# A change to a kernel

A Trainium2 kernel in raw Bass for eight cores. Each change is traced through the code before it is run; then its result is given, and at the end why.

## The inputs

From the reference program:

~~~python
D_MODEL = 1024
BATCH = 32
SEQ = 2048
DEPTH = 2
GRID_W = 64
CTX_LEN = 256
W_CONV = D_MODEL
W_LRU = D_MODEL
W_EVEN = W_CONV + W_LRU
N_LRU_HEADS = 8
LRU_HEAD_DIM = W_LRU // N_LRU_HEADS
CONV_WIDTH = 31
CONV_PAD = (15, 15)
SHORT_CONV_WIDTH = 4
SHORT_CONV_PAD = (2, 1)
LRU_C = 8.0
W_POOL = 2 * D_MODEL
POOL_WINDOWS = (2, 4, 8, 16)
N_POOL_GROUPS = len(POOL_WINDOWS)
POOL_GROUP_DIM = W_POOL // N_POOL_GROUPS
N_EVEN = (DEPTH + 1) // 2
N_ODD = DEPTH // 2
RMS_EPS = 1e-6
LN_EPS = 1e-5
def setup_inputs(seed: int = 0) -> dict:
    key = jax.random.key(seed)
    ks = jax.random.split(key, 32)
    f32 = jnp.float32
    def nrm(k, shape, s):
        return s * jax.random.normal(k, shape, f32)
    ua = jax.random.uniform(ks[20], (N_EVEN, 2, W_LRU), f32, 0.9, 0.999)
    pa = ua ** (1.0 / LRU_C)
    lam = jnp.log(pa) - jnp.log1p(-pa)
    return {
        "x": nrm(ks[0], (BATCH, SEQ, D_MODEL), 1.0),
        "c": nrm(ks[1], (BATCH, D_MODEL), 1.0),
        "ctx": nrm(ks[2], (BATCH, CTX_LEN, D_MODEL), 1.0),
        "c_ctx": nrm(ks[3], (D_MODEL,), 1.0),
        "norm_g": 1.0 + nrm(ks[4], (DEPTH, D_MODEL), 0.1),
        "mod_w": nrm(ks[5], (DEPTH, D_MODEL, 3 * D_MODEL), 0.5 * D_MODEL ** -0.5),
        "mod_b": nrm(ks[6], (DEPTH, 3 * D_MODEL), 0.02),
        "ev_w_in": nrm(ks[7], (N_EVEN, D_MODEL, 3 * W_CONV + 2 * W_LRU), D_MODEL ** -0.5),
        "ev_conv_w": nrm(ks[8], (N_EVEN, CONV_WIDTH, W_CONV), CONV_WIDTH ** -0.5),
        "ev_conv_b": nrm(ks[9], (N_EVEN, W_CONV), 0.02),
        "ev_ln_g": 1.0 + nrm(ks[10], (N_EVEN, W_CONV), 0.1),
        "ev_ln_b": nrm(ks[11], (N_EVEN, W_CONV), 0.02),
        "ev_sconv_w": nrm(ks[12], (N_EVEN, SHORT_CONV_WIDTH, W_LRU), SHORT_CONV_WIDTH ** -0.5),
        "ev_sconv_b": nrm(ks[13], (N_EVEN, W_LRU), 0.02),
        "ev_w_r": nrm(ks[14], (N_EVEN, 2, N_LRU_HEADS, LRU_HEAD_DIM, LRU_HEAD_DIM), LRU_HEAD_DIM ** -0.5),
        "ev_b_r": nrm(ks[15], (N_EVEN, 2, W_LRU), 0.02),
        "ev_w_i": nrm(ks[16], (N_EVEN, 2, N_LRU_HEADS, LRU_HEAD_DIM, LRU_HEAD_DIM), LRU_HEAD_DIM ** -0.5),
        "ev_b_i": nrm(ks[17], (N_EVEN, 2, W_LRU), 0.02),
        "ev_lam": lam,
        "ev_w_out": nrm(ks[18], (N_EVEN, W_EVEN, D_MODEL), W_EVEN ** -0.5),
        "od_w_in": nrm(ks[21], (N_ODD, D_MODEL, 2 * W_POOL), D_MODEL ** -0.5),
        "od_w_grp": nrm(ks[22], (N_ODD, N_POOL_GROUPS, POOL_GROUP_DIM, POOL_GROUP_DIM), POOL_GROUP_DIM ** -0.5),
        "od_scale": 1.0 + nrm(ks[23], (N_ODD, W_POOL), 0.1),
        "od_w_out": nrm(ks[24], (N_ODD, W_POOL, D_MODEL), W_POOL ** -0.5),
        "final_g": 1.0 + nrm(ks[25], (D_MODEL,), 0.1),
    }
~~~

## The kernel

This version passes the check below. Parts that the changes do not touch are left out, as marked.

~~~python
import math
import numpy as np
import concourse.bass as bass
import concourse.mybir as mybir
from concourse.bass_utils import run_bass_kernel_spmd
F32 = mybir.dt.float32
BF16 = mybir.dt.bfloat16
AF = mybir.ActivationFunctionType
ALU = mybir.AluOpType
NB = 4
T = 2048
D = 1024
CTX = 256
NT = 4
RMS_EPS = 1e-6
# ... lines 16 to 24 stand in the diff
        self.complete = name in counts
        self.known = counts.setdefault(name, {})
        self.by = by
        self.n = 0
    def up(self, *event):
        self.n += self.by
        self.known[event] = self.n
        return self.sem, self.by
# ... lines 33 to 35 left out
class Banks:
# ... lines 37 to 40 left out
    def fill(self, group, emptied_by, *event):
        b = self.n % 8
        self.n += 1
        self.where[group] = b
        was, self.emptied[b] = self.emptied[b], (emptied_by, event)
        return self.tensor[:, b * 512:(b + 1) * 512], None if was is None else was[0][was[1]]
# ... lines 47 to 49 left out
def build_program(counts, where):
    nc = bass.Bass("TRN2", target_bir_lowering=False)
    dt_in = lambda name, shape: nc.dram_tensor(name, shape, F32, kind="ExternalInput").ap()
    x_d = dt_in("x", [NB, T, D])
    ctx_d = dt_in("ctx", [NB * CTX, D])
    prm_d = dt_in("prm", [NROW, D])
# ... lines 56 to 72 stand in the diff
    tot = 0
    for n_, s_ in sizes:
# ... lines 75 to 77 left out
    def fv(name, n, o=0):
        return arena[:, off[name] + o: off[name] + o + n]
# ... lines 80 to 93 stand in the diff
    gwf = [fv("gw", 256, i * 256).bitcast(BF16).rearrange("p (g m) -> p g m", g=4) for i in range(2)]
    sdiag = fv("sdiag", 512).bitcast(BF16).rearrange("p (s k m) -> p s k m", s=2, k=4)
    prmT = fv("prmT", 8 * NROW).rearrange("p (k r) -> p k r", k=8)
    modT = fv("modT", 240).rearrange("p (l m b) -> p l m b", l=2, m=24)
    gsT = fv("gsT", 80).rearrange("p (l k b) -> p l k b", l=2, k=8)
# ... lines 99 to 105 left out
    ident, identb = fv("ident", 128), fv("identb", 64).bitcast(BF16)
    ones_bf = fv("ones", 64).bitcast(BF16)
    pool = fv("pool", 256).bitcast(BF16).rearrange("p (g t) -> p g t", g=4)
    xbpb = fv("xbpb", 1032).bitcast(BF16)
    HSb = [scr[3], scr[0]]
    u_f, B4, B5, B6, B1 = scr[1], scr[2], scr[3], scr[4], scr[0]
    psall = nc.alloc_psum_tensor("psall", [128, 8 * 512], F32)
    ps = Banks(psall, where)
# ... lines 114 to 119 stand in the diff
    xs = [fv("ubf", 1024), fv("xbpb", 1024), fv("cw2", 1024), fv("gw", 1024)]
    nbf = [fv("scr", 512, 4 * 2048 + i * 512).bitcast(BF16) for i in range(4)]
    groups = [("c", 0), ("c", 1)] + [("x", b, t) for b in range(NB) for t in range(NT)] + [("1", t) for t in range(4 * NB)]
    before = {g: groups[i - 1] if i else None for i, g in enumerate(groups)}
# ... lines 124 to 140 left out
    for bi in range(NB):
# ... lines 142 to 153 left out
    def lview(i):
        return fv("R1", 1024, 4096 + (i % 4) * 1024).bitcast(BF16).rearrange("p (a b) -> p a b", a=8)
    sig = lambda name, by=1: Signal(nc, name, counts, by)
    mm = sig("matmuls_done")
# ... lines 158 to 163 stand in the diff
    xr_in = [sig("residual_loaded%d" % i, 16) for i in range(4)]
    x1_out = [sig("x1_stored%d" % i, 16) for i in range(2)]
    out_st = [sig("output_stored%d" % i, 16) for i in range(4)]
# ... lines 167 to 176 left out
    cz_ok, csd_ok, sd_ok, cx_ok, cu_ok, cub_ok = (sig(n) for n in (
        "ctx_pad_zeroed", "ctx_short_taps_done", "short_taps_done", "ctx_xb_done", "ctx_u_done", "ctx_u_bf_done"))
# ... lines 179 to 186 stand in the diff
        "conv_gate_tanh", "conv_in_done", "conv_done", "scans_added", "gb_tanh", "gb_silu", "yb_done"))
    ysq_ok, mean_ok, m2_ok, var_ok, veps_ok, lstd_ok, lrs_ok, nb_ok = (sig(n) for n in (
        "ln_squares", "ln_mean", "ln_mean_sq", "ln_var", "ln_var_eps", "ln_std", "ln_rstd", "ln_shift"))
    ga_ok, l1_ok, l2_ok, ls_ok, ya_ok = (sig(n) for n in ("ga_silu", "ln_scaled", "ln_shifted", "ln_silu", "ya_done"))
# ... lines 191 to 198 left out
    def ctx_views(j):
        s_ = fv("R2" if j % 2 == 0 else "R4", 4 * T)
# ... lines 201 to 206 left out
    RSv = lambda t: scr[0][:, (t % 2) * 512:(t % 2 + 1) * 512]
    NBv = lambda t: scr[0][:, 1024 + (t % 2) * 512:1024 + (t % 2 + 1) * 512]
    sq2 = [scr[2][:, i * 256:(i + 1) * 256].bitcast(BF16) for i in range(2)]
    m2 = scr[2][:, 512:1024]
    tA = [scr[3][:, 0:512], scr[3][:, 512:1024]]
    tB = [scr[3][:, 1024:1536], scr[3][:, 1536:2048]]
# ... lines 213 to 224 left out
        for kc in range(8):
# ... lines 226 to 242 left out
        for bi in range(NB):
# ... lines 244 to 247 left out
        o, free = ps.fill(("mod", l, blk), mod_ok, l, 2 * blk + 1)
# ... lines 249 to 257 left out
        for kc in range(8):
# ... lines 259 to 338 left out
    def te_conv_in(bi, j, t):
# ... lines 340 to 344 left out
        for kind, wv, done in (("va", wA, cv_ok), ("vg", wB, sg_ok)):
            o, free = ps.fill((kind, bi, j, t), done, bi, j, t)
            P.wait_ge(*free)
            for kc in range(8):
# ... lines 349 to 363 stand in the diff
        for j in range(8):
# ... lines 365 to 379 stand in the diff
            for t in range(NT):
                o, free = ps.fill(("gb", bi, j, t), gbs_ok, bi, j, t)
# ... lines 382 to 386 left out
            if bi == 0 and j < 4:
# ... lines 388 to 407 stand in the diff
            for kc in range(8):
                ins = P.matmul(out=o, lhsT=wview("ga", bi, j // 2)[:, kc, (j % 2) * 128:(j % 2 + 1) * 128],
                               rhs=H0v[:, kc, tsl(t)], start=(kc == 0), stop=(kc == 7))
            ins.then_inc(*mm.up("ga", bi, t, j))
    def te_gate_rows(l, b):
        for h in range(2):
            o, free = ps.fill(("gbc", l, b, h), gbc_ok, l, b, h)
            P.wait_ge(*free)
            for q in range(4):
                ins = P.transpose(out=o[:, q * 128:(q + 1) * 128], in_=bc_ap(modT[:, l, 16 + 4 * h + q, b:b + 1], 128),
                                  identity=ident)
            ins.then_inc(*mm.up("gbc", l, b, h))
    def te_out0_tile(bi, n):
        for h in range(2):
            o, free = ps.fill(("out", bi, n, h), res_ok, 0, bi, n, h)
            P.wait_ge(*free)
            for k in range(16):
                kk = (k + 8) % 16
                if n == 0 and h == 0 and kk % 2 == 0:
                    P.wait_ge(*wo0_in[kk // 2][bi])
                if n == 0 and k == 0:
# ... lines 429 to 435 stand in the diff
    def te_out0(bi):
# ... lines 437 to 446 stand in the diff
                if t == 3 and q == 0:
# ... lines 448 to 509 left out
        for kc in range(8):
# ... lines 511 to 513 left out
        A.activation(out=t5a, in_=prmT[:, :, 0:5], func=AF.Tanh, scale=0.5).then_inc(*tnh_ok.up("c"))
        lam = prmT[:, :, R_LAM:R_LAM + 2]
        A.activation(out=tv(0), in_=lam, func=AF.Abs).then_inc(*lca.up("abs"))
        A.wait_ge(*lca["abs"])
        A.activation(out=tv(0), in_=tv(0), func=AF.Exp, scale=-1.0).then_inc(*lca.up("exp"))
# ... lines 519 to 534 left out
        for bi in range(NB):
# ... lines 536 to 538 left out
    def sc_squares(key):
# ... lines 540 to 551 left out
        A.activation(out=std[p], in_=ssq[p], func=AF.Sqrt, scale=1.0 / D, bias=epsr).then_inc(*std_ok.up(*key))
    def sc_modulate(key):
        l, b = modulation(key)
        for kc in range(8):
            if key == ("1", 0) and kc == 0:
                A.wait_ge(*ya_ok[NB - 1, 3, 7])
                A.wait_ge(*gs_ok[1, 7])
            elif key == ("1", 1) and kc == 0:
# ... lines 560 to 567 stand in the diff
    def sc_ctx_head(j):
        u = ctx_views(j)[0]
        if j >= 2:
            A.wait_ge(*hctx_ok[j - 2, 1])
        else:
            A.wait_ge(*cz_ok["all"])
# ... lines 574 to 577 left out
        for h in range(2):
            A.wait_ge(*mm["csc", j, h])
            A.activation(out=u[:, tsl(h)], in_=ps["csc", j, h], func=AF.Identity,
                         bias=prmT[:, j, R_SB:R_SB + 1]).then_inc(*cu_ok.up(j, h))
    def sc_ctx_fronts(j):
        u, ubc, TRc, Ec, HSc = ctx_views(j)
        for d in range(2):
            for gi, dst in ((0, TRc[d]), (1, HSc[d])):
                for h in range(2):
                    A.wait_ge(*mm["cg", j, d, gi, h])
                    A.activation(out=dst[:, tsl(h)], in_=ps["cg", j, d, gi, h], func=AF.Tanh, scale=0.5,
                                 bias=lc[:, gi, j, d:d + 1]).then_inc(*ctn_ok.up(j, d, gi, h))
            A.wait_ge(*ctn_ok[j, d, 0, 1])
            A.activation(out=Ec[d], in_=TRc[d], func=AF.Exp, scale=lc[:, 3, j, d:d + 1],
                         bias=lc[:, 4, j, d:d + 1]).then_inc(*cex_ok.up(j, d, 0))
# ... lines 593 to 599 left out
    def sc_fronts(bi, j, sis):
        for si in sis:
# ... lines 602 to 617 left out
            A.activation(out=TR, in_=TR, func=AF.Exp, scale=lc[:, 2, j, d:d + 1],
                         bias=lc[:, 2, j, d:d + 1]).then_inc(*ex_ok.up(bi, j, si, 1))
# ... lines 620 to 624 left out
    def sc_head(bi, j):
# ... lines 626 to 635 left out
        for t in range(NT):
            A.wait_ge(*mm["sc", bi, j, t])
            A.activation(out=u_f[:, tsl(t)], in_=ps["sc", bi, j, t], func=AF.Identity,
                         bias=prmT[:, j, R_SB:R_SB + 1]).then_inc(*u_ok.up(bi, j, t))
    def sc_conv_gate(bi, j, t):
        A.wait_ge(*mm["vg", bi, j, t])
        if t >= 2:
            A.wait_ge(*cv_ok[bi, j, t - 2])
# ... lines 644 to 653 stand in the diff
            A.wait_ge(*consts["pool", 3, "out"])
# ... lines 655 to 659 left out
        for j in range(8):
# ... lines 661 to 663 left out
            sc_roots(bi, j, (0, 1))
# ... lines 665 to 687 stand in the diff
    def sc_ya(bi, t):
        for j in range(8):
            n = t * 8 + j
# ... lines 691 to 704 stand in the diff
        sc_ln_root(bi, 1)
# ... lines 706 to 760 left out
        A.activation(out=fstd[p], in_=fssq[p], func=AF.Sqrt, scale=1.0 / D, bias=epsr).then_inc(*fstd_ok.up(t))
# ... lines 762 to 764 left out
        V.scalar_tensor_tensor(out=t5a, in0=t5a, scalar=1.0, in1=prmT[:, :, 0:5], op0=ALU.add,
                               op1=ALU.mult).then_inc(*sc_ok.up("f"))
        V.wait_ge(*sc_ok["f"])
        V.tensor_scalar(out=scT, in0=t5a, scalar1=0.5, scalar2=None, op0=ALU.mult).then_inc(*sc_ok.up("bf"))
        lam = prmT[:, :, R_LAM:R_LAM + 2]
        V.tensor_scalar(out=lc[:, 0], in0=prmT[:, :, R_BR:R_BR + 2], scalar1=0.5, scalar2=None, op0=ALU.mult)
        V.tensor_scalar(out=lc[:, 1], in0=prmT[:, :, R_BI:R_BI + 2], scalar1=0.5, scalar2=None, op0=ALU.mult)
        V.wait_ge(*lca["exp"])
        V.tensor_scalar(out=tv(1), in0=tv(0), scalar1=2.0, scalar2=None, op0=ALU.add).then_inc(*lcd.up("den"))
        V.wait_ge(*lcd["den"])
        V.reciprocal(out=tv(1), in_=tv(1)).then_inc(*lcd.up("rden"))
        V.wait_ge(*lcd["rden"])
        V.tensor_tensor(out=tv(1), in0=tv(1), in1=tv(0), op=ALU.mult).then_inc(*lcd.up("z"))
        V.wait_ge(*lcd["z"])
        V.tensor_tensor(out=tv(2), in0=tv(1), in1=tv(1), op=ALU.mult).then_inc(*lcd.up("zz"))
        V.memset(ap=tv(3), constant=1.0 / 15.0).then_inc(*lcd.up("s15"))
# ... lines 781 to 786 left out
        V.tensor_tensor(out=tv(3), in0=tv(3), in1=tv(1), op=ALU.mult).then_inc(*lcd.up("log"))
        V.tensor_scalar(out=tv(4), in0=lam, scalar1=-1.0, scalar2=0.0, op0=ALU.mult, op1=ALU.max).then_inc(*lcd.up("relu"))
        V.wait_ge(*lcd["relu"])
        V.scalar_tensor_tensor(out=tv(4), in0=tv(3), scalar=2.0, in1=tv(4), op0=ALU.mult, op1=ALU.add).then_inc(*lcd.up("sp"))
        V.wait_ge(*lcd["sp"])
        V.tensor_scalar(out=lc[:, 3], in0=tv(4), scalar1=-8.0, scalar2=None, op0=ALU.mult)
        V.tensor_scalar(out=lc[:, 2], in0=tv(4), scalar1=-4.0, scalar2=None, op0=ALU.mult)
        V.tensor_scalar(out=lc[:, 4], in0=tv(4), scalar1=-8.0, scalar2=LN025, op0=ALU.mult, op1=ALU.add).then_inc(*lcd.up("all"))
        V.memset(ap=xbc[0][:, :, 0:2], constant=0.0).then_inc(*cz_ok.up(0))
        V.memset(ap=xbc[0][:, :, CTX + 2:CTX + 3], constant=0.0).then_inc(*cz_ok.up(1))
        V.memset(ap=xbc[1][:, :, 0:2], constant=0.0).then_inc(*cz_ok.up(2))
        V.memset(ap=xbc[1][:, :, CTX + 2:CTX + 3], constant=0.0).then_inc(*cz_ok.up("all"))
# ... lines 799 to 814 left out
        for bi in range(NB):
# ... lines 816 to 827 left out
        for kc in range(8):
# ... lines 829 to 833 left out
        V.reciprocal(out=rstd[p], in_=std[p]).then_inc(*rstd_ok.up(*key))
# ... lines 835 to 851 left out
        V.tensor_copy(out=ubc, in_=u).then_inc(*cub_ok.up(j))
# ... lines 853 to 861 left out
    def ve_ctx_backs(j):
# ... lines 863 to 877 left out
        for d in range(2):
            V.wait_ge(*csc_ok[j, d, NB - 1])
            last = CTX - 1 if d == 0 else 0
            V.tensor_copy(out=hctx[:, :, j, d:d + 1],
                          in_=HSc[d].rearrange("p (b t) -> p b t", b=NB)[:, :, last:last + 1]).then_inc(*hctx_ok.up(j, d))
# ... lines 883 to 888 left out
    def ve_taps(bi, j):
        for i in range(4):
# ... lines 891 to 903 stand in the diff
        else:
            V.wait_ge(*n_ok["x", bi, 3, 3])
            V.memset(ap=xbpb[:, 0:2], constant=0.0)
        ve_taps(bi, j)
        V.wait_ge(*u_ok[bi, j, 3])
        if j > 0:
            V.wait_ge(*mm["g", bi, j - 1, 3, 1, 1])
        V.tensor_copy(out=ubf[:, 0:T], in_=u_f[:, 0:T]).then_inc(*ub_ok.up(bi, j))
# ... lines 912 to 918 left out
    def ve_backs(bi, j, sis):
        for si in sis:
# ... lines 921 to 927 left out
            if d == 0:
                ini = hctx[:, bi, j, 0:1] if h == 0 else HSb[0][:, 1023:1024]
                V.tensor_tensor_scan(out=hsv, data0=TR, data1=E, initial=ini, op0=ALU.mult,
                                     op1=ALU.add).then_inc(*sc_done.up(bi, j, si))
            else:
                ini = hctx[:, bi, j, 1:2] if h == 1 else HSb[1][:, 1024:1025]
                V.tensor_tensor_scan(out=rev_ap(hsv), data0=rev_ap(TR), data1=rev_ap(E), initial=ini, op0=ALU.mult,
                                     op1=ALU.add).then_inc(*sc_done.up(bi, j, si))
    def ve_conv_in(bi, j, t):
# ... lines 937 to 964 stand in the diff
            ve_backs(bi, j, (2, 3))
            V.wait_ge(*sc_done[bi, j, 3])
            V.tensor_tensor(out=B5[:, 0:T], in0=B5[:, 0:T], in1=B1[:, 0:T], op=ALU.add).then_inc(*add_ok.up(bi, j))
            for t in range(NT):
# ... lines 969 to 973 left out
                V.scalar_tensor_tensor(out=Ybv[:, j, tsl(t)], in0=B5[:, tsl(t)], scalar=0.5, in1=B4[:, tsl(t)], op0=ALU.mult,
                                       op1=ALU.mult).then_inc(*yb_ok.up(bi, j, t))
# ... lines 976 to 981 stand in the diff
        V.wait_ge(*mm["lns", bi, t])
        V.tensor_scalar(out=NBv(t), in0=ps["lns", bi, t], scalar1=1.0 / D, scalar2=None, op0=ALU.mult).then_inc(*mean_ok.up(bi, t))
        V.wait_ge(*mean_ok[bi, t])
        V.tensor_tensor(out=m2, in0=NBv(t), in1=NBv(t), op=ALU.mult).then_inc(*m2_ok.up(bi, t))
        V.wait_ge(*mm["lnq", bi, t, 7])
        V.wait_ge(*m2_ok[bi, t])
        V.scalar_tensor_tensor(out=RSv(t), in0=ps["lnq", bi, t], scalar=1.0 / D, in1=m2, op0=ALU.mult,
                               op1=ALU.subtract).then_inc(*var_ok.up(bi, t))
        V.wait_ge(*var_ok[bi, t])
        V.tensor_scalar(out=RSv(t), in0=RSv(t), scalar1=0.0, scalar2=LN_EPS, op0=ALU.max, op1=ALU.add).then_inc(*veps_ok.up(bi, t))
    def ve_ln_shift(bi, t):
        V.wait_ge(*lstd_ok[bi, t])
        V.reciprocal(out=RSv(t), in_=RSv(t)).then_inc(*lrs_ok.up(bi, t))
        V.wait_ge(*lrs_ok[bi, t])
        V.scalar_tensor_tensor(out=NBv(t), in0=NBv(t), scalar=-1.0, in1=RSv(t), op0=ALU.mult,
                               op1=ALU.mult).then_inc(*nb_ok.up(bi, t))
        V.wait_ge(*nb_ok[bi, t])
    def ve_ya(bi, t):
        for j in range(9):
            n = t * 8 + j
# ... lines 1002 to 1012 stand in the diff
    def ve_gate_rows(l, b):
        for h in range(2):
            V.wait_ge(*mm["gbc", l, b, h])
            V.tensor_copy(out=gbc[l][:, h * 512:(h + 1) * 512], in_=ps["gbc", l, b, h]).then_inc(*gbc_ok.up(l, b, h))
    def ve_residual(l, key, group, slot):
        for h in range(2):
# ... lines 1019 to 1022 left out
            V.tensor_tensor(out=xr[slot][:, h * 512:(h + 1) * 512], in0=o, in1=xr[slot][:, h * 512:(h + 1) * 512],
                            op=ALU.add).then_inc(*res_ok.up(l, *key, h))
    def ve_res0(bi, n):
        V.wait_ge(*xr_in[n % 2]["0", bi, n])
        ve_residual(0, (bi, n), ("out",), n % 2)
    def ve_out0(bi):
        nxt = (lambda g: ("x", bi + 1, g)) if bi < NB - 1 else (lambda g: ("1", g))
        ve_ln(bi, 0)
        ve_gate_rows(0, bi)
        ve_ln(bi, 1)
        ve_ln_shift(bi, 0)
        ve_ya(bi, 0)
        ve_ln_shift(bi, 1)
        ve_ya(bi, 1)
# ... lines 1037 to 1082 left out
        V.reciprocal(out=frstd[p], in_=fstd[p]).then_inc(*frs_ok.up(t))
# ... lines 1084 to 1092 left out
        kind, key = name[0], name[1:]
# ... lines 1094 to 1102 left out
    def gpsimd_program():
        G.memset(ap=ident, constant=0.0).then_inc(*consts.up("zero"))
        G.wait_ge(*consts["zero"])
        G.affine_select(out=ident, in_=ident, pattern=[[-1, 128]], compare_op=ALU.not_equal, fill=1.0, base=0,
                        channel_multiplier=1).then_inc(*consts.up("ident"))
        G.memset(ap=ones_bf, constant=1.0).then_inc(*consts.up("ones"))
        G.memset(ap=epsr, constant=RMS_EPS).then_inc(*consts.up("epsr"))
        G.memset(ap=epsl, constant=LN_EPS).then_inc(*consts.up("epsl"))
        G.memset(ap=xbpb[:, 2 + T:3 + T], constant=0.0).then_inc(*consts.up("pad"))
        G.wait_ge(*consts["ident"])
        G.tensor_copy(out=identb, in_=ident).then_inc(*consts.up("all"))
# ... lines 1114 to 1127 left out
        for bi in range(NB):
            n = place["xb", bi, 0]
            if bi > 0:
                load_ring(n)
# ... lines 1132 to 1137 stand in the diff
                if n + 2 + j < n + 8:
                    load_ring(n + 2 + j)
                if bi == 0 and j < 3:
                    for i in range(4 * j + 4, 4 * j + 8):
                        load_late(i)
# ... lines 1143 to 1149 stand in the diff
        for i in range(16):
            G.dma_start(out=Wgv[:, i], in_=wg_d[i].rearrange("p (k m) -> p k m", k=8)).then_inc(*wg_in[i].up("all"))
        for i in range(8):
            G.dma_start(out=Wo1v[:, 2 * i:2 * i + 2, :],
                        in_=wout1_d[i].rearrange("p (k m) -> p k m", k=2)).then_inc(*wo1_in[i].up("all"))
# ... lines 1155 to 1158 left out
        G.dma_start(out=wview(*name), in_=plan[name][0].rearrange("p (a b) -> p a b", a=plan[name][1])).then_inc(
            *ring_in[i % 4].up(*name))
# ... lines 1161 to 1164 left out
        G.dma_start(out=lview(i), in_=modw_d[12 * l + blk].rearrange("p (a b) -> p a b", a=8)).then_inc(*late_in[i % 4].up(i))
    def load_conv(n):
        bi, k = n // 8, n % 8
        if k >= 3:
            pk = k - 3
            G.wait_ge(*mm["va" if pk % 2 == 0 else "vg", bi, 2 * (pk // 2) + 1, 3])
        elif k == 0:
            if bi == 0:
                G.wait_ge(*hctx_ok[7, 1])
            else:
                G.wait_ge(*mm["out", bi - 1, 15, 1])
# ... lines 1176 to 1181 stand in the diff
        else:
            G.wait_ge(*n_ok["x", bi, 3, 3])
        G.dma_start(out=gwf[j % 2], in_=wgate_d[j].rearrange("p (g m) -> p g m", g=4)).then_inc(*gw_in[j % 2].up("x", bi, j))
    def pool_matrices():
        pm = fv("R4", 128, 7680)
        G.wait_ge(*consts["all"])
        for g, w in enumerate(POOL_W):
            if g > 0:
                G.wait_ge(*consts["pool", g - 1, "out"])
            G.memset(ap=pm, constant=1.0 / w).then_inc(*consts.up("pool", g, "fill"))
            G.wait_ge(*consts["pool", g, "fill"])
# ... lines 1193 to 1207 left out
            G.tensor_tensor(out=pool[:, g, :], in0=pm, in1=ident, op=ALU.subtract).then_inc(*consts.up("pool", g, "out"))
    def load_tokens(key):
        for i in range(4):
            if before[key]:
                S.wait_ge(*n_ok[before[key] + (i,)])
# ... lines 1213 to 1216 left out
            else:
                b, n = key[1] // 4, key[1] % 4 * 4 + i
# ... lines 1219 to 1226 stand in the diff
        for j in range(8):
            S.wait_ge(*wf_ok[j, 3])
# ... lines 1229 to 1231 left out
            if j % 2 == 1 and j < 7:
# ... lines 1233 to 1246 stand in the diff
                    load_tokens(nxt(2))
                elif n == 15 and bi < NB - 1:
                    load_tokens(nxt(3))
                if n >= 2:
                    S.wait_ge(*res_ok[0, bi, n - 2, 1])
                    S.dma_start(out=x1_d[bi, (n - 2) * 128:(n - 1) * 128, :], in_=xr[n % 2]).then_inc(
                        *x1_out[n % 2].up(bi, n - 2))
                    S.wait_ge(*x1_out[n % 2][bi, n - 2])
                S.dma_start(out=xr[n % 2], in_=x_d[bi, n * 128:(n + 1) * 128, :]).then_inc(*xr_in[n % 2].up("0", bi, n))
            for n in (14, 15):
                S.wait_ge(*res_ok[0, bi, n, 1])
                S.dma_start(out=x1_d[bi, n * 128:(n + 1) * 128, :], in_=xr[n % 2]).then_inc(*x1_out[n % 2].up(bi, n))
        load_tokens(("1", 1))
        S.wait_ge(*ya_ok[NB - 1, 3, 7])
        S.dma_start(out=fgb, in_=bass.AP(prm_d.tensor, prm_d[R_FG:R_FG + 1, :].offset, [[0, 128], [1, D]])).then_inc(
            *fg_in.up("all"))
# ... lines 1263 to 1287 left out
def _prm_rows(inp, core):
    b0 = core * NB
    rows = np.zeros((NROW, D), np.float32)
    rows[R_C:R_C + 4] = inp["c"][b0:b0 + 4]
# ... lines 1292 to 1299 stand in the diff
    rows[R_SB] = inp["ev_sconv_b"][0]
    rows[R_BR:R_BR + 2] = inp["ev_b_r"][0]
# ... lines 1302 to 1304 left out
    rows[R_FG] = inp["final_g"]
    return rows
def kernel(**inp):
    inp = {k_: np.asarray(v) for k_, v in inp.items()}
# ... lines 1309 to 1314 left out
    cols = lambda w, nk, nc_: np.ascontiguousarray(
        w.reshape(nk, 128, w.shape[1] // nc_, nc_).transpose(2, 1, 0, 3)).reshape(-1, 128, nk * nc_)
    rows = lambda w: np.ascontiguousarray(w.reshape(-1, 2, 128, w.shape[1]).transpose(0, 2, 1, 3)).reshape(-1, 128, 2048)
# ... lines 1318 to 1326 stand in the diff
        "od_w_grp": np.concatenate([cols(wgrp[g], 4, 512) for g in range(4)], axis=0),
# ... lines 1328 to 1339 left out
~~~

## The check

Each version is built for the chip and then run in the instruction-level simulator with its race detector on. The run must end, and the outputs must be finite and agree with the reference within bounds. A version can fail by a data race, a semaphore race, a deadlock, NaN or inf, wrong values, a read of memory that it has not written, or a refusal by the build. The simulator fills memory that was never written with NaN and refuses most reads of bytes that still belong to an earlier tile.

## Change 1, to the kernel above

~~~diff
--- before.py
+++ after.py
@@ -16,9 +16,9 @@
 LN_EPS = 1e-5
 LN025 = math.log(0.25)
 POOL_W = (2, 4, 8, 16)
-R_C, R_CCTX, R_NG, R_MODB, R_CW, R_CB, R_LG, R_LB, R_SW, R_SB, R_BR, R_BI, R_LAM, R_OS, R_FG = \
-    0, 4, 5, 7, 13, 44, 45, 46, 47, 51, 52, 54, 56, 58, 60
-NROW = 64
+R_C, R_CCTX, R_NG, R_MODB, R_LG, R_LB, R_SW, R_SB, R_BR, R_BI, R_LAM, R_OS, R_FG = \
+    0, 4, 5, 7, 13, 14, 15, 19, 20, 22, 24, 26, 28
+NROW = 32
 class Signal:
     def __init__(self, nc, name, counts, by=1):
         self.sem = nc.alloc_semaphore(name)
@@ -56,17 +56,21 @@
     modw_d = dt_in("mod_w", [24, 128, 2048])
     win0_d = dt_in("ev_w_in", [20, 128, 2048])
     wgate_d = dt_in("ev_w_gate", [8, 128, 512])
+    wcv_d = dt_in("ev_conv_w", [8, 128, 5120])
+    cb_d = dt_in("ev_conv_b", [128, 64])
     wout0_d = dt_in("ev_w_out", [8, 128, 2048])
     wu_d = dt_in("od_w_u", [8, 128, 2048])
     wgrp_d = dt_in("od_w_grp", [4, 128, 2048])
     wg_d = dt_in("od_w_gate", [16, 128, 1024])
     wout1_d = dt_in("od_w_out", [8, 128, 2048])
     x1_d = nc.dram_tensor("x1", [NB, T, D], F32).ap()
+    u_d = nc.dram_tensor("conv_in", [2, 128, 8, 256], BF16).ap()
+    yc_d = nc.dram_tensor("conv_out", [2, 128, 8, 256], BF16).ap()
     wug_d = nc.dram_tensor("wug", [D, 2 * D], BF16).ap()
     out_d = nc.dram_tensor("out", [NB, T, D], F32, kind="ExternalOutput").ap()
     V, A, P, G, S = nc.vector, nc.scalar, nc.tensor, nc.gpsimd, nc.sync
-    sizes = [("R1", 4 * T), ("R2", 4 * T), ("R3", 4 * T), ("R4", 4 * T), ("scr", 5 * 2048), ("ubf", 1024), ("cw2", 1024),
-             ("ring", 4 * 1024), ("gw", 512), ("sdiag", 512), ("xbpb", 1032), ("prmT", 8 * NROW), ("modT", 240), ("gsT", 80),
+    sizes = [("R1", 4 * T), ("R2", 4 * T + 16), ("R3", 4 * T), ("R4", 4 * T), ("scr", 5 * 2048), ("ubf", 1024), ("cw2", 1024),
+             ("ring", 4 * 1024), ("gw", 512), ("sdiag", 512), ("xbpb", 1032), ("sgt", 512), ("cbias", 64), ("prmT", 8 * NROW), ("modT", 240), ("gsT", 80),
              ("lc", 96), ("hctx", 64), ("scT", 20), ("misc", 64), ("ident", 128), ("identb", 64), ("ones", 64),
              ("pool", 256)]
     off = {}
@@ -80,14 +84,17 @@
     octb = lambda r: fv(r, 4 * T).bitcast(BF16).rearrange("p (k t) -> p k t", k=8)
     hexb = lambda r: fv(r, 4 * T).bitcast(BF16).rearrange("p (k t) -> p k t", k=16)
     H0v, Ybv, Ycv, Wo0v = octb("R3"), octb("R1"), octb("R4"), hexb("R2")
-    Wugv, Wgv, Wo1v = octb("R3"), fv("R1", 4 * T).bitcast(BF16).rearrange("p (b k m) -> p b k m", b=16, k=8), hexb("R4")
+    Wugv, Wgv, Wo1v = octb("R4"), fv("R1", 4 * T).bitcast(BF16).rearrange("p (b k m) -> p b k m", b=16, k=8), hexb("R3")
     y1 = fv("R2", 4096).bitcast(BF16).rearrange("p (k t) -> p k t", k=16)
     v1 = fv("R2", 4096, 4096).bitcast(BF16).rearrange("p (q c) -> p q c", q=4)
-    r2 = fv("R2", 4 * T)
-    upad = r2[:, 0:1040].bitcast(BF16)[:, 0:T + 30]
-    diagb = [r2[:, 1040 + i * 1984:1040 + (i + 1) * 1984].bitcast(BF16).rearrange("p (k m) -> p k m", k=31) for i in range(2)]
-    sgt = [r2[:, 5008:5520], r2[:, 5520:6032]]
-    ringBf = [r2[:, 6032:7056].bitcast(BF16), r2[:, 7056:8080].bitcast(BF16), fv("cw2", 1024).bitcast(BF16)]
+    r2 = fv("R2", 4 * T + 16)
+    cout = r2[:, 0:1024].bitcast(BF16).rearrange("p (g m) -> p g m", g=8)
+    cin = r2[:, 1024:2048].bitcast(BF16).rearrange("p (q m) -> p q m", q=8)
+    wcv = r2[:, 2048:4608].bitcast(BF16).rearrange("p (g s m) -> p g s m", g=8, s=5)
+    ucv = r2[:, 4608:5648].bitcast(BF16).rearrange("p (g m) -> p g m", g=8)
+    ringBf = [r2[:, 5648:6672].bitcast(BF16), r2[:, 6672:7696].bitcast(BF16), fv("cw2", 1024).bitcast(BF16)]
+    sgt = [r2[:, 7696:8208], fv("sgt", 512)]
+    cbias = fv("cbias", 64)
     scr = [fv("scr", 2048, i * 2048) for i in range(5)]
     ubf = fv("ubf", 1024).bitcast(BF16)
     ringf = [fv("ring", 1024, i * 1024).bitcast(BF16) for i in range(4)]
@@ -114,6 +121,12 @@
     tsl = lambda t: slice(t * 512, (t + 1) * 512)
     def bc_ap(ap, n):
         return bass.AP(ap.tensor, ap.offset, [list(ap.ap[0]), [0, n]])
+    def phased(ap):
+        return ap.rearrange("p (m q) -> p q m", q=8)
+    def by_phase(ap):
+        return ap.rearrange("p (q m) -> p q m", q=8)
+    def ycv(j, t):
+        return by_phase(Ycv[:, j, :])[:, :, t * 64:(t + 1) * 64]
     def rev_ap(ap):
         n = ap.shape[1]
         return bass.AP(ap.tensor, ap.offset + (n - 1), [list(ap.ap[0]), [-1, n]])
@@ -158,6 +171,12 @@
     ring_in = [sig("ring_loaded%d" % i, 16) for i in range(4)]
     ringB_in = [sig("conv_weights_loaded%d" % i, 16) for i in range(3)]
     late_in = [sig("late_mod_loaded%d" % i, 16) for i in range(4)]
+    wcv_in = sig("conv_taps_loaded", 16)
+    u_st = [sig("conv_in_stored%d" % i, 16) for i in range(2)]
+    u_in = [sig("conv_in_loaded%d" % i, 16) for i in range(2)]
+    yc_st = [sig("conv_out_stored%d" % i, 16) for i in range(2)]
+    yc_in = [sig("conv_out_loaded%d" % i, 16) for i in range(2)]
+    cb_in = sig("conv_bias_loaded", 16)
     gw_in = [sig("gate_weights_loaded%d" % i, 16) for i in range(2)]
     cgw_in = [sig("ctx_gate_weights_loaded%d" % i, 16) for i in range(2)]
     xs_in = [sig("tokens_loaded%d" % i, 16) for i in range(4)]
@@ -179,8 +198,8 @@
     ctn_ok, cex_ok, cms_ok, chu_ok, csq_ok, ceh_ok, csc_ok, hctx_ok = (sig(n) for n in (
         "ctx_tanh", "ctx_exp", "ctx_gap", "ctx_iu", "ctx_root", "ctx_bx", "ctx_scan", "ctx_state"))
     wf_ok = sig("folded_done")
-    pad_ok, dg_ok, xb_ok, u_ok, ub_ok = (sig(n) for n in (
-        "conv_pad_zeroed", "conv_taps_done", "xb_done", "u_done", "u_bf_done"))
+    pad_ok, xb_ok, u_ok, ub_ok = (sig(n) for n in (
+        "conv_pad_zeroed", "xb_done", "u_done", "u_bf_done"))
     tn_ok, ex_ok, ms_ok, hu_ok, rt_ok, eh_ok, sc_done = (sig(n) for n in (
         "gate_tanh", "decay_exp", "gap_done", "iu_done", "root_done", "bx_done", "scan_done"))
     sg_ok, cv_ok, cb_ok, add_ok, gbt_ok, gbs_ok, yb_ok = (sig(n) for n in (
@@ -349,15 +368,18 @@
                 ins = P.matmul(out=o, lhsT=wv[:, kc, jj * 128:(jj + 1) * 128], rhs=H0v[:, kc, tsl(t)],
                                start=(kc == 0), stop=(kc == 7))
             ins.then_inc(*mm.up(kind, bi, j, t))
-    def te_conv(bi, j, t):
-        o, free = ps.fill(("cv", bi, j, t), cb_ok, bi, j, t)
-        P.wait_ge(*free)
-        P.wait_ge(*cv_ok[bi, j, min(t + 1, NT - 1)])
-        P.wait_ge(*dg_ok[bi, j])
-        for tap in range(31):
-            ins = P.matmul(out=o, lhsT=diagb[j % 2][:, tap, :], rhs=upad[:, t * 512 + tap:t * 512 + tap + 512],
-                           start=(tap == 0), stop=(tap == 30))
-        ins.then_inc(*mm.up("cv", bi, j, t))
+    def te_conv(bi, j):
+        P.wait_ge(*wcv_in[bi, j])
+        P.wait_ge(*u_in[j % 2][bi, j])
+        for i in range(4):
+            o, free = ps.fill(("cv", bi, j, i), cb_ok, bi, j, 2 * i + 1)
+            P.wait_ge(*free)
+            for h in range(2):
+                g = 2 * i + h
+                for s_ in range(5):
+                    ins = P.matmul(out=o[:, h * 256:(h + 1) * 256], lhsT=wcv[:, g, s_, :], rhs=ucv[:, g, s_:s_ + 256],
+                                   start=(s_ == 0), stop=(s_ == 4))
+            ins.then_inc(*mm.up("cv", bi, j, i))
     def te_lru(bi):
         te_head(bi, 0)
         P.wait_ge(*pad_ok[bi, 1])
@@ -365,15 +387,13 @@
             P.wait_ge(*gw_in[j % 2]["x", bi, j])
             P.wait_ge(*ub_ok[bi, j])
             te_gates(bi, j, (0, 1))
+            if j > 0:
+                te_conv(bi, j - 1)
             for t in range(NT):
                 te_conv_in(bi, j, t)
             te_gates(bi, j, (2, 3))
-            te_conv(bi, j, 0)
-            te_conv(bi, j, 1)
             if j < 7:
                 te_head(bi, j + 1)
-            te_conv(bi, j, 2)
-            te_conv(bi, j, 3)
             if j % 2 == 0:
                 P.wait_ge(*ring_in[place["gb", bi, j // 2] % 4]["gb", bi, j // 2])
             wB, jj = wview("gb", bi, j // 2), j % 2
@@ -388,20 +408,21 @@
                 for i in range(4 * j, 4 * j + 4):
                     P.wait_ge(*late_in[i % 4][i])
                     te_mod(*late[i], lview(i))
+        te_conv(bi, 7)
     def te_stats(bi, t):
         os_, free = ps.fill(("lns", bi, t), mean_ok, bi, t)
         P.wait_ge(*free)
         oq, free = ps.fill(("lnq", bi, t), var_ok, bi, t)
         P.wait_ge(*free)
         for j in range(8):
-            P.wait_ge(*cb_ok[bi, j, t])
-            ins = P.matmul(out=os_, lhsT=ones_bf, rhs=Ycv[:, j, tsl(t)], start=(j == 0), stop=(j == 7))
+            P.wait_ge(*yc_in[j % 2][bi, j])
+            ins = P.matmul(out=os_, lhsT=ones_bf, rhs=ycv(j, t), start=(j == 0), stop=(j == 7))
             if j == 7:
                 ins.then_inc(*mm.up("lns", bi, t))
             P.wait_ge(*ysq_ok[bi, t, j])
             P.matmul(out=oq, lhsT=ones_bf, rhs=sq2[j % 2], start=(j == 0), stop=(j == 7)).then_inc(*mm.up("lnq", bi, t, j))
-    def te_ga(bi, t):
-        for j in range(8):
+    def te_ga(bi, t, js=range(8)):
+        for j in js:
             P.wait_ge(*ring_in[place["ga", bi, j // 2] % 4]["ga", bi, j // 2])
             o, free = ps.fill(("ga", bi, t, j), ga_ok, bi, t, j)
             P.wait_ge(*free)
@@ -429,7 +450,7 @@
                     P.wait_ge(*yb_ok[bi, 7, 3])
                 if n % 4 == 0 and h == 0 and k == 8:
                     P.wait_ge(*ya_ok[bi, n // 4, 7])
-                yv = Ycv if kk < 8 else Ybv
+                yv = H0v if kk < 8 else Ybv
                 ins = P.matmul(out=o, lhsT=yv[:, kk % 8, n * 128:(n + 1) * 128], rhs=Wo0v[:, kk, h * 512:(h + 1) * 512],
                                start=(k == 0), stop=(k == 15))
             ins.then_inc(*mm.up("out", bi, n, h))
@@ -437,10 +458,11 @@
         nxt = (lambda g: ("x", bi + 1, g)) if bi < NB - 1 else (lambda g: ("1", g))
         if bi == 0:
             P.wait_ge(*mod_ok[1, 23])
+        te_ga(bi, 0, range(4))
         te_stats(bi, 0)
+        te_stats(bi, 1)
         te_gate_rows(0, bi)
-        te_stats(bi, 1)
-        te_ga(bi, 0)
+        te_ga(bi, 0, range(4, 8))
         te_ga(bi, 1)
         for t in range(NT):
             for q in range(4):
@@ -560,8 +582,6 @@
                 A.wait_ge(*res_ok[0, NB - 1, 15, 1])
             elif key == ("c", 0) and kc == 0:
                 A.wait_ge(*gs_ok[0, 7])
-            elif key[0] == "x" and key[1] > 0 and key[2] == 0 and kc == 0:
-                A.wait_ge(*mm["ga", key[1] - 1, 3, 7])
             A.wait_ge(*mm[("T",) + key + (kc,)])
             A.activation(out=normed(key, kc), in_=ps[("T",) + key + (kc,)], func=AF.Identity, scale=gsT[:, l, kc, b:b + 1],
                          bias=modT[:, l, kc, b:b + 1]).then_inc(*hn_ok.up(*key, kc))
@@ -644,10 +664,6 @@
         elif j > 0:
             A.wait_ge(*cv_ok[bi, j - 1, t + 2])
         A.activation(out=sgt[t % 2], in_=ps["vg", bi, j, t], func=AF.Tanh, scale=0.5).then_inc(*sg_ok.up(bi, j, t))
-    def sc_conv_out(bi, j, t):
-        A.wait_ge(*mm["cv", bi, j, t])
-        A.activation(out=Ycv[:, j, tsl(t)], in_=ps["cv", bi, j, t], func=AF.Identity,
-                     bias=prmT[:, j, R_CB:R_CB + 1]).then_inc(*cb_ok.up(bi, j, t))
     def sc_lru(bi):
         if bi == 0:
             A.wait_ge(*hctx_ok[7, 1])
@@ -665,23 +681,20 @@
             sc_conv_gate(bi, j, 2)
             sc_conv_gate(bi, j, 3)
             sc_fronts(bi, j, (2, 3))
-            sc_conv_out(bi, j, 0)
-            sc_conv_out(bi, j, 1)
             if j < 7:
                 sc_head(bi, j + 1)
             sc_roots(bi, j, (2, 3))
-            sc_conv_out(bi, j, 2)
-            sc_conv_out(bi, j, 3)
             A.wait_ge(*sc_done[bi, j, 3])
             for t in range(NT):
                 A.wait_ge(*mm["gb", bi, j, t])
                 A.activation(out=B4[:, tsl(t)], in_=ps["gb", bi, j, t], func=AF.Tanh, scale=0.5).then_inc(*gbt_ok.up(bi, j, t))
     def sc_ln_squares(bi, t):
         for j in range(8):
+            A.wait_ge(*yc_in[j % 2][bi, j])
             if t > 0 or j >= 2:
                 pt, pj = (t, j - 2) if j >= 2 else (t - 1, j + 6)
                 A.wait_ge(*mm["lnq", bi, pt, pj])
-            A.activation(out=sq2[j % 2], in_=Ycv[:, j, tsl(t)], func=AF.Square).then_inc(*ysq_ok.up(bi, t, j))
+            A.activation(out=by_phase(sq2[j % 2]), in_=ycv(j, t), func=AF.Square).then_inc(*ysq_ok.up(bi, t, j))
     def sc_ln_root(bi, t):
         A.wait_ge(*veps_ok[bi, t])
         A.activation(out=RSv(t), in_=RSv(t), func=AF.Sqrt).then_inc(*lstd_ok.up(bi, t))
@@ -691,14 +704,14 @@
             if n >= 2:
                 A.wait_ge(*ya_ok[bi, (n - 2) // 8, (n - 2) % 8])
             A.wait_ge(*mm["ga", bi, t, j])
-            A.activation(out=tA[j % 2], in_=ps["ga", bi, t, j], func=AF.Silu).then_inc(*ga_ok.up(bi, t, j))
+            A.activation(out=tA[j % 2].rearrange("p (q m) -> p m q", q=8), in_=ps["ga", bi, t, j].rearrange("p (m q) -> p m q", q=8),
+                         func=AF.Silu).then_inc(*ga_ok.up(bi, t, j))
             A.wait_ge(*l2_ok[bi, t, j])
             A.activation(out=tB[j % 2], in_=tB[j % 2], func=AF.Silu, scale=prmT[:, j, R_LG:R_LG + 1],
                          bias=prmT[:, j, R_LB:R_LB + 1]).then_inc(*ls_ok.up(bi, t, j))
     def sc_out0(bi):
         nxt = (lambda g: ("x", bi + 1, g)) if bi < NB - 1 else (lambda g: ("1", g))
         A.wait_ge(*yb_ok[bi, 7, 3])
-        A.wait_ge(*cb_ok[bi, 7, 3])
         sc_ln_squares(bi, 0)
         sc_ln_squares(bi, 1)
         sc_ln_root(bi, 0)
@@ -891,13 +904,6 @@
             ins = V.tensor_scalar(out=sdiag[:, j % 2, i, :], in0=ident, scalar1=prmT[:, j, R_SW + i:R_SW + i + 1], scalar2=None,
                                   op0=ALU.mult)
         ins.then_inc(*sd_ok.up("x", bi, j))
-    def ve_conv_taps(bi, j):
-        if j >= 2:
-            V.wait_ge(*mm["cv", bi, j - 2, 3])
-        for tap in range(31):
-            ins = V.tensor_scalar(out=diagb[j % 2][:, tap, :], in0=ident, scalar1=prmT[:, j, R_CW + tap:R_CW + tap + 1], scalar2=0.5,
-                                  op0=ALU.mult, op1=ALU.mult)
-        ins.then_inc(*dg_ok.up(bi, j))
     def ve_head(bi, j):
         if j >= 2:
             V.wait_ge(*mm["sc", bi, j - 2, 3])
@@ -937,28 +943,37 @@
         V.wait_ge(*sg_ok[bi, j, t])
         V.wait_ge(*mm["va", bi, j, t])
         if j > 0 and t == 0:
-            V.wait_ge(*mm["cv", bi, j - 1, 3])
-        V.scalar_tensor_tensor(out=upad[:, 15 + t * 512:15 + (t + 1) * 512], in0=sgt[t % 2], scalar=1.0, in1=ps["va", bi, j, t],
-                               op0=ALU.add, op1=ALU.mult).then_inc(*cv_ok.up(bi, j, t))
+            V.wait_ge(*u_st[(j - 1) % 2][bi, j - 1])
+        V.scalar_tensor_tensor(out=cin[:, :, t * 64:(t + 1) * 64].rearrange("p q m -> p m q"),
+                               in0=sgt[t % 2].rearrange("p (m q) -> p m q", q=8), scalar=1.0,
+                               in1=ps["va", bi, j, t].rearrange("p (m q) -> p m q", q=8), op0=ALU.add,
+                               op1=ALU.mult).then_inc(*cv_ok.up(bi, j, t))
+    def ve_conv(bi, j):
+        if j > 0:
+            V.wait_ge(*yc_st[(j - 1) % 2][bi, j - 1])
+        for g in range(8):
+            V.wait_ge(*mm["cv", bi, j, g // 2])
+            V.tensor_scalar(out=cout[:, g, :], in0=ps["cv", bi, j, g // 2][:, (g % 2) * 256:(g % 2 + 1) * 256], scalar1=0.5,
+                            scalar2=cbias[:, 8 * j + g:8 * j + g + 1], op0=ALU.mult, op1=ALU.add).then_inc(*cb_ok.up(bi, j, g))
     def ve_lru(bi):
         if bi == 0:
             V.wait_ge(*hctx_ok[7, 1])
             V.wait_ge(*csc_ok[7, 1, NB - 1])
+            V.wait_ge(*cb_in["all"])
         else:
             V.wait_ge(*mm["out", bi - 1, 15, 1])
-        V.memset(ap=upad[:, 0:15], constant=0.0).then_inc(*pad_ok.up(bi, 0))
-        V.memset(ap=upad[:, 15 + T:30 + T], constant=0.0).then_inc(*pad_ok.up(bi, 1))
+        V.memset(ap=ucv[:, :, 0:2], constant=0.0).then_inc(*pad_ok.up(bi, 0))
+        V.memset(ap=ucv[:, :, 258:260], constant=0.0).then_inc(*pad_ok.up(bi, 1))
         ve_head(bi, 0)
-        ve_conv_taps(bi, 0)
         for j in range(8):
             ve_fronts(bi, j, (0, 1))
             ve_conv_in(bi, j, 0)
             ve_conv_in(bi, j, 1)
+            if j > 0:
+                ve_conv(bi, j - 1)
             ve_backs(bi, j, (0, 1))
             ve_conv_in(bi, j, 2)
             ve_conv_in(bi, j, 3)
-            if j < 7:
-                ve_conv_taps(bi, j + 1)
             ve_fronts(bi, j, (2, 3))
             if j < 7:
                 ve_head(bi, j + 1)
@@ -976,6 +991,7 @@
             if bi == 0 and j < 4:
                 for i in range(4 * j, 4 * j + 4):
                     ve_mod(*late[i])
+        ve_conv(bi, 7)
         if bi == 0:
             ve_gains(1)
     def ve_ln(bi, t):
@@ -1002,11 +1018,14 @@
             if j < 8:
                 if n >= 2:
                     V.wait_ge(*ya_ok[bi, (n - 2) // 8, (n - 2) % 8])
-                V.tensor_tensor(out=tB[j % 2], in0=Ycv[:, j, tsl(t)], in1=RSv(t), op=ALU.mult).then_inc(*l1_ok.up(bi, t, j))
+                V.tensor_tensor(out=by_phase(tB[j % 2]), in0=ycv(j, t), in1=by_phase(RSv(t)),
+                                op=ALU.mult).then_inc(*l1_ok.up(bi, t, j))
             if j > 0:
                 V.wait_ge(*ls_ok[bi, t, j - 1])
-                V.tensor_tensor(out=Ycv[:, j - 1, tsl(t)], in0=tA[(j - 1) % 2], in1=tB[(j - 1) % 2],
-                                op=ALU.mult).then_inc(*ya_ok.up(bi, t, j - 1))
+                if j == 1:
+                    V.wait_ge(*mm["ga", bi, t, 7])
+                V.tensor_tensor(out=phased(H0v[:, j - 1, tsl(t)]), in0=by_phase(tA[(j - 1) % 2]),
+                                in1=by_phase(tB[(j - 1) % 2]), op=ALU.mult).then_inc(*ya_ok.up(bi, t, j - 1))
             if j < 8:
                 V.wait_ge(*l1_ok[bi, t, j])
                 V.tensor_tensor(out=tB[j % 2], in0=tB[j % 2], in1=NBv(t), op=ALU.add).then_inc(*l2_ok.up(bi, t, j))
@@ -1132,6 +1151,7 @@
             load_ring(n + 1)
             for j in range(8):
                 load_gates(bi, j)
+                load_taps(bi, j)
                 if j % 2 == 0:
                     load_conv(bi * 8 + j)
                     load_conv(bi * 8 + j + 1)
@@ -1143,7 +1163,9 @@
             for i in range(4):
                 load_ring(place["ga", bi, i])
             G.wait_ge(*mm["cv", bi, 7, 3])
-            for i in (4, 5, 6, 7, 0, 1, 2, 3):
+            for i in (4, 5, 6, 7, 3, 2, 1, 0):
+                if i == 1:
+                    G.wait_ge(*yc_st[1][bi, 7])
                 G.dma_start(out=Wo0v[:, 2 * i:2 * i + 2, :],
                             in_=wout0_d[i].rearrange("p (k m) -> p k m", k=2)).then_inc(*wo0_in[i].up(bi))
         G.wait_ge(*mm["out", NB - 1, 15, 1])
@@ -1176,6 +1198,14 @@
             G.wait_ge(*n_ok["x", bi, 3, 3])
         G.dma_start(out=cview(n), in_=win0_d[(k % 2) * 4 + k // 2].rearrange("p (a b) -> p a b", a=8)).then_inc(
             *ringB_in[n % 3].up(n))
+    def load_taps(bi, j):
+        if j > 0:
+            G.wait_ge(*mm["cv", bi, j - 1, 3])
+        elif bi > 0:
+            G.wait_ge(*mm["out", bi - 1, 15, 1])
+        else:
+            G.wait_ge(*hctx_ok[7, 1])
+        G.dma_start(out=wcv.rearrange("p g s m -> p (g s m)"), in_=wcv_d[j]).then_inc(*wcv_in.up(bi, j))
     def load_gates(bi, j):
         if j >= 2:
             G.wait_ge(*mm["g", bi, j - 2, 3, 1, 1])
@@ -1219,8 +1249,32 @@
                 S.wait_ge(*x1_out[n % 2][b, n])
                 src = x1_d[b, n * 128:(n + 1) * 128, :]
             S.dma_start(out=xs[i], in_=src).then_inc(*xs_in[i].up(*key, i))
+    def turn_in(bi, j):
+        S.wait_ge(*cv_ok[bi, j, 3])
+        if j >= 2:
+            S.wait_ge(*u_in[j % 2][bi, j - 2])
+        S.dma_start(out=u_d[j % 2], in_=cin).then_inc(*u_st[j % 2].up(bi, j))
+        S.wait_ge(*u_st[j % 2][bi, j])
+        if j > 0:
+            S.wait_ge(*mm["cv", bi, j - 1, 3])
+        else:
+            S.wait_ge(*pad_ok[bi, 1])
+        for q in range(8):
+            S.dma_start(out=ucv[q * 16:(q + 1) * 16, :, 2:258],
+                        in_=u_d[j % 2].rearrange("(g c) q m -> q c g m", c=16)[q]).then_inc(
+                *u_in[j % 2].up(*((bi, j) if q == 7 else (bi, j, q))))
+    def turn_out(bi, j):
+        S.wait_ge(*cb_ok[bi, j, 7])
+        if j >= 2:
+            S.wait_ge(*yc_in[j % 2][bi, j - 2])
+        for q in range(8):
+            S.dma_start(out=yc_d[j % 2].rearrange("(g c) q m -> q c g m", c=16)[q], in_=cout[q * 16:(q + 1) * 16, :, :]).then_inc(
+                *yc_st[j % 2].up(*((bi, j) if q == 7 else (bi, j, q))))
+        S.wait_ge(*yc_st[j % 2][bi, j])
+        S.dma_start(out=by_phase(Ycv[:, j, :]), in_=yc_d[j % 2]).then_inc(*yc_in[j % 2].up(bi, j))
     def sync_program():
         S.dma_start(out=scr[0][0:NROW, 0:1024], in_=prm_d[:, 0:1024]).then_inc(*prm_in.up("all"))
+        S.dma_start(out=cbias, in_=cb_d).then_inc(*cb_in.up("all"))
         load_tokens(("c", 0))
         load_tokens(("c", 1))
         load_tokens(("x", 0, 0))
@@ -1233,14 +1287,19 @@
                 load_tokens(("x", 0, j // 2 + 1))
         for bi in range(NB):
             nxt = (lambda g: ("x", bi + 1, g)) if bi < NB - 1 else (lambda g: ("1", g))
+            for j in range(8):
+                if j > 0:
+                    turn_out(bi, j - 1)
+                turn_in(bi, j)
             S.wait_ge(*mm["gb", bi, 7, 3])
             load_tokens(nxt(0))
+            turn_out(bi, 7)
             S.wait_ge(*yb_ok[bi, 7, 3])
             for n in range(16):
                 if n == 8 and bi < NB - 1:
                     load_tokens(nxt(1))
                 elif n == 8:
-                    S.wait_ge(*mm["ga", NB - 1, 3, 7])
+                    S.wait_ge(*ya_ok[NB - 1, 3, 7])
                     for kc in range(8):
                         S.dma_start(out=Wugv[:, kc, :], in_=wug_d[kc * 128:(kc + 1) * 128, :]).then_inc(*wug_in[kc].up("all"))
                 if n == 13 and bi < NB - 1:
@@ -1292,8 +1351,6 @@
     rows[R_CCTX] = inp["c_ctx"]
     rows[R_NG:R_NG + 2] = inp["norm_g"]
     rows[R_MODB:R_MODB + 6] = inp["mod_b"].reshape(6, D)
-    rows[R_CW:R_CW + 31] = inp["ev_conv_w"][0]
-    rows[R_CB] = inp["ev_conv_b"][0]
     rows[R_LG] = inp["ev_ln_g"][0]
     rows[R_LB] = inp["ev_ln_b"][0]
     rows[R_SW:R_SW + 4] = inp["ev_sconv_w"][0]
@@ -1318,9 +1375,20 @@
     wmod, win1, wgrp = f("mod_w"), f("od_w_in")[0], f("od_w_grp")[0]
     wu = np.ascontiguousarray(win1[:, 0:2 * D].T)
     gates = np.stack([f("ev_w_r")[0], f("ev_w_i")[0]], axis=2)
+    taps = f("ev_conv_w")[0].reshape(31, 8, 8, 16)
+    wcv = np.zeros((8, 8, 16, 8, 5, 8, 16), np.float32)
+    ch = np.arange(16)
+    for s_ in range(5):
+        for p_ in range(8):
+            for q_ in range(8):
+                k_ = 8 * (s_ - 2) + p_ - q_ + 15
+                if 0 <= k_ < 31:
+                    wcv[:, p_, ch, :, s_, q_, ch] = taps[k_].transpose(2, 0, 1)
     shared = {
         "mod_w": np.concatenate([cols(wmod[0], 8, 256), cols(wmod[1], 8, 256)], axis=0),
         "ev_w_in": cols(f("ev_w_in")[0], 8, 256),
+        "ev_conv_w": wcv.reshape(8, 128, 5120),
+        "ev_conv_b": np.ascontiguousarray(np.broadcast_to(f("ev_conv_b")[0].reshape(64, 16).T[None], (8, 16, 64))).reshape(128, 64),
         "ev_w_gate": np.ascontiguousarray(gates.transpose(1, 3, 0, 2, 4)).reshape(8, 128, 512),
         "ev_w_out": rows(f("ev_w_out")[0]),
         "od_w_u": np.concatenate([cols(wu[g * 512:(g + 1) * 512], 4, 512) for g in range(4)], axis=0),
~~~

### Trace

1. Hunks in order.
- Parameter rows: NROW 64 to 32, the R_CW and R_CB rows dropped.
- DRAM: `ev_conv_w`, `ev_conv_b`, scratch `u_d` and `yc_d`.
- Arena: R2 grows by 16 words, with new `sgt` and `cbias`. R2 is re-cut into `cout`, `cin`, `wcv`, `ucv`, `ringBf`, `sgt[0]`. Wug moves to R4, Wo1 to R3.
- Helpers `phased`, `by_phase`, `ycv`; semaphores wcv_in, u_st, u_in, yc_st, yc_in, cb_in; `dg_ok` removed.
- TensorE: `te_conv` is per j, 4 banks, delayed by one j; `te_stats` waits yc_in; `te_ga` takes `js`; out reads H0v; `te_out0` is reordered.
- ScalarE: `sc_conv_out` removed, as is the H0 wait in `sc_modulate`; phased views in squares and silu.
- VectorE: phased `ve_conv_in`, new `ve_conv`, ya written into H0v behind `mm["ga", bi, t, 7]`.
- GpSimd: `load_taps`, new Wo0 order.
- Sync: `turn_in`, `turn_out`, the Wug wait.
- Host: tap matrices and bias.

2. R2 extents. `cout` 0..1024, `cin` 1024..2048, `wcv` 2048..4608 (8·5·128 bf16 = 2560 words), `ucv` 4608..5648 (8·260 bf16 = 1040 words), rings to 7696, `sgt[0]` to 8208 = 4·2048+16. They are exact and disjoint. `ucv` is read at `s_:s_ + 256`, at most 260; columns 0:2 and 258:260 are memset and 2:258 come from the DMAs, so no byte is unwritten.

3. Turn-in for j=0, 1, 7. `cin` is stored after `cv_ok[bi, j, 3]`. The eight loads share one semaphore, and the name (bi, j) belongs only to q=7, so the wait needs all 8·16 = 128 increments of that batch. `ucv` reuse is held by `mm["cv", bi, j - 1, 3]`, or by `pad_ok[bi, 1]` at j=0. `cin` reuse is held by V's wait on `u_st`. `u_d[0]` at j=2 waits `u_in[0][bi, 0]`. Closed.

4. Turn-out. `cout` is rewritten only after `V.wait_ge(*yc_st[(j - 1) % 2][bi, j - 1])`. `yc_d` slots wait for `yc_in` of j-2. TensorE's and ScalarE's readers of Ycv wait `yc_in[j % 2][bi, j]`; VectorE's, in `ve_ya`, come behind `mm["lns", bi, t]`, which PE signals only after those waits of its own. Wo0 chunk i covers words 1024i..1024i+1023; chunks 1 and 0 come last, after `yc_st[1][bi, 7]`, and chunks 2 to 7 cover only data whose readers precede `mm["cv", bi, 7, 3]`. Closed.

5. Can the delayed convolution jam the banks in `te_lru`? Taking the gates as filling eight banks for si 0 and 1, as the index (si, gi, half) suggests, cv of j-1 takes four and va0, vg0, va1, vg1 the other four; va2 then needs cv bank 0. V runs `ve_conv_in` 0 and 1, then `ve_conv(bi, j - 1)`, which empties it through `cb_ok`. V does not need va2 before that. `load_taps(bi, j)` waits cv of j-1, which PE issues before the `te_conv_in` of j that needs the later `load_conv`. No cycle here.

6. Two accumulation groups share a cv bank, halves h=0 and h=1. The start of h=1 clears the bank's written bits, but group h=0 has already had its five matmuls and its data stay. The Trainium skill's PSUM page says only bits are cleared, not data. Nothing accumulates there later. Closed.

7. H0v now holds ya while image bi+1 is normalised into it, and the A wait on ga was removed. Where PE issues the transposes of the next image relative to the out tiles is left out. Sync loads group 1 at n=8 and group 2 at n=13, which suggests they trail the out tiles of the same columns, but this cannot be settled from the printed lines.

8. `te_out0` order, counting bank fills by `b = self.n % 8`. Let the first fill be bank a:
- `te_ga(bi, 0, range(4))`: a, a+1, a+2, a+3, for ga (0,0) to (0,3).
- `te_stats(bi, 0)`: a+4 (lns), a+5 (lnq).
- `te_stats(bi, 1)`: a+6, a+7.
- `te_gate_rows(0, bi)`, h=0: the ninth fill, bank a again.
The previous tenant of bank a is ga (bi,0,0), so `P.wait_ge(*free)` waits `ga_ok[bi, 0, 0]`. Who raises that, and when?

9. `ga_ok` is raised only by the Silu in `sc_ya`. `sc_out0` runs `sc_ln_squares(bi, 0)`, `sc_ln_squares(bi, 1)`, `sc_ln_root(bi, 0)`, and the next printed line, directly adjacent, is `sc_ln_root(bi, 1)`. So `sc_ya(bi, 0)` is behind `sc_ln_root(bi, 1)`, whose first line is `A.wait_ge(*veps_ok[bi, 1])`.

10. `veps_ok[bi, 1]` comes from the end of `ve_ln(bi, 1)`. `ve_out0` is unchanged: `ve_ln(bi, 0)`, `ve_gate_rows(0, bi)`, `ve_ln(bi, 1)`. `ve_gate_rows` begins with `V.wait_ge(*mm["gbc", l, b, h])`, which PE signals only after the transposes of `te_gate_rows`. Those stand behind PE's wait for `ga_ok[bi, 0, 0]`.

11. The circle, at bi=0:
- PE, at gate rows h=0, waits ScalarE's `ga_ok[0, 0, 0]`.
- ScalarE, at `sc_ln_root(0, 1)`, waits VectorE's `veps_ok[0, 1]`.
- VectorE, at `ve_gate_rows(0, 0)`, waits PE's `mm["gbc", 0, 0, 0]`.
Could something open it? ScalarE passes squares and root(0), since stats(0) is consumed by `ve_ln(0, 0)`, and PE finishes stats(1) on its own banks. All three engines then arrive at these waits, each in its own instruction order, and no other instruction raises those events. In the old order the gate rows were fills three and four, ahead of every ga of this image, so the loop did not exist. It is the four early ga fills that place a ScalarE-held tenant under the gate rows.

12. Remaining places. Holding ya behind `mm["ga", bi, t, 7]` protects H0v from being overwritten under ga's reads. Wug into R4 waits `ya_ok[NB - 1, 3, 7]`, after the last Ycv read. Wo1 into R3 follows `mm["out", NB - 1, 15, 1]`. The tap index k = 8(s-2)+p-q+15 matches an input offset of k-15.

13. Weighing: the circle of steps 8 to 11 holds on every schedule at the first image, after a convolution phase in which nothing printed fails. The H0v ordering of step 7 is only possible and comes later. The forecast is a hang in `te_out0(0)`.

Verdict before the run: it deadlocks (chance of passing: 4 in 100).

### Result

The version deadlocked.

~~~text
DeadlockException: Deadlock detected!
simulate(): machine quiescent with 5 timeline(s) still parked — deadlock:
  Core 0: ACT waits for DVE, DVE waits for PE, PE waits for ACT.
  Core 0: ACT is stuck at I-24598 (EventSemaphore, just before kernel.py:700): ln_var_eps (Sem234) is 1 and must be >= 2. DVE I-31556 (TensorScalarPtr, kernel.py:1007) would add 1, but comes 12 instructions after I-31544, where DVE is stuck; 14 more instructions would add to it.
  Core 0: DVE is stuck at I-31544 (EventSemaphore, just before kernel.py:1035): matmuls_done (Sem100) is 550 and must be >= 551. PE I-3468 (Matmult, kernel.py:438) would add 1, but comes 4 instructions after I-3464, where PE is stuck; 2473 more instructions would add to it.
  Core 0: PE is stuck at I-3464 (EventSemaphore, just before kernel.py:438): ga_silu (Sem238) is 0 and must be >= 1. ACT I-24601 (Activation, kernel.py:707) would add 1, but comes 3 instructions after I-24598, where ACT is stuck; 127 more instructions would add to it.
  Core 0: SP is stuck at I-37974 (EventSemaphore, just before kernel.py:1311): residual_added (Sem245) is 0 and must be >= 2. DVE I-31668 (TensorTensor, kernel.py:1042) would add 1, but comes 124 instructions after I-31544, where DVE is stuck; 255 more instructions would add to it.
  Core 0: PL is stuck at I-37436 (EventSemaphore, just before kernel.py:1181): matmuls_done (Sem100) is 550 and must be >= 608. PE I-3468 (Matmult, kernel.py:438) would add 1, but comes 4 instructions after I-3464, where PE is stuck; 2473 more instructions would add to it.
~~~

## Trying a fix

Steps 8 to 11 found this fault: PE waits for ga_silu 1, ACT for ln_var_eps 2, DVE for matmuls_done 551. Two early ga tiles plus six stats and gate fills use eight banks. A later gate copy alone would not do: ga (0,4) would need ga_ok[0, 0, 2], held behind V's wait for ga (0,7).

~~~diff
--- before.py
+++ after.py
@@ -459,9 +459,9 @@
         if bi == 0:
             P.wait_ge(*mod_ok[1, 23])
-        te_ga(bi, 0, range(4))
+        te_ga(bi, 0, range(2))
         te_stats(bi, 0)
         te_stats(bi, 1)
         te_gate_rows(0, bi)
-        te_ga(bi, 0, range(4, 8))
+        te_ga(bi, 0, range(2, 8))
         te_ga(bi, 1)
         for t in range(NT):
~~~

The gate rows now take banks a+6 and a+7, last held by the convolution. The next two ga tiles need only ga_ok (0,0) and (0,1), raised before the wait for ya; the last four reuse banks of the stats. So ga (0,7) completes. The risk lies in the left-out tail: the same V wait at t = 2 and 3 beside out tiles, and the H0v order of step 7. No count or space changes. Chance of passing: 70 in 100.

The patched version passed the check.

The run confirms that the circle is gone and that neither `ve_ya`'s wait for `mm["ga", bi, t, 7]` nor the H0v order of step 7 fails in the simulator; the patched version was not run on a chip. The patch cures the fault by bank count alone. It gives up two of the four ga tiles that the change put ahead of the stats. The forecast's concern for t = 2 and 3 rested on left-out lines.

## Why change 1 failed

The rule comes from the code: each engine waits in its own program order, and a rotating bank carries the wait for its previous tenant. Before the change, no bank of the gate rows had a ga tile of the same image as its tenant, because both stats and the gate rows were filled ahead of `te_ga(bi, 0)`. A chip would hang as well; the Trainium skill's page on debugging hangs lists unsatisfiable semaphore waits as a cause.

The trace in hindsight. Step 8 decided it, counting `te_gate_rows` as the ninth fill. Steps 9 to 11 then found the three waits that the message prints, at image 0. Recounted, these hold: 4+2+2 fills before the gate rows, R2's end at 8208 words, 128 increments per turn-in batch, and the old gate rows at fills three and four.

Step 12 holds on the protection of H0v, but the trace did not follow the new wait for `mm["ga", bi, t, 7]` back to the banks. With four early ga tiles it would have closed a second circle, at ga (0,4).

Step 5 took the gate fill count from an index, and step 7 left the H0v ordering open because the lines are not printed. The failing run reached `te_out0`, so the delayed convolution did not jam for image 0. The patched version leaves the lines of step 7 unchanged, so the simulator found no fault there; that settles nothing about a chip.

To carry over. When fills of a rotating PSUM bank pool are reordered, count the fills to the first reuse, name the engine that empties that earlier tenant, and follow that engine's in-order waits to see whether any needs, directly or through another engine, a result the waiting engine has yet to issue. Repeat this for the reuses that follow.
